# A change to a kernel

A Trainium2 kernel in raw Bass. Each change is traced through the code before it is run; then its result is given, and at the end why.

## The inputs

From the reference program:

~~~python
D_MODEL = 1024
BATCH = 1
SEQ = 512
DEPTH = 2
CTX_LEN = 256
GRID_W = 64
Q_BLOCK = 128
ROPE_THETA = 10000.0
EPS = 1e-6
F_GROUPS = 4
F_GROUP_DIM = 128
F_WIDTH = F_GROUPS * F_GROUP_DIM
MLA_HEADS = 8
MLA_Q_RANK = 256
MLA_KV_RANK = 256
MLA_NOPE_DIM = 64
MLA_ROPE_DIM = 32
MLA_QK_DIM = MLA_NOPE_DIM + MLA_ROPE_DIM
MLA_V_DIM = 64
MLA_WIDTH = MLA_HEADS * MLA_V_DIM
GQA_HEADS = 8
GQA_KV_HEADS = 2
GQA_GROUP = GQA_HEADS // GQA_KV_HEADS
GQA_HEAD_DIM = 64
GQA_WIDTH = GQA_HEADS * GQA_HEAD_DIM
GQA_KV_WIDTH = GQA_KV_HEADS * GQA_HEAD_DIM
N_BRANCHES = 3
D_FF = 4 * D_MODEL
N_MOD = 6
KV_COLS = MLA_KV_RANK + MLA_ROPE_DIM + 2 * GQA_KV_WIDTH
KV_SPLITS = (MLA_KV_RANK, MLA_KV_RANK + MLA_ROPE_DIM, MLA_KV_RANK + MLA_ROPE_DIM + GQA_KV_WIDTH)
REST_SPLITS = (F_WIDTH, F_WIDTH + MLA_Q_RANK, F_WIDTH + MLA_Q_RANK + GQA_WIDTH)
IN_COLS = KV_COLS + F_WIDTH + MLA_Q_RANK + GQA_WIDTH + N_BRANCHES * D_MODEL
HEAD_DIM = 64
N_A_LAYERS = DEPTH // 2
MEM_HEADS = 4
def setup_inputs(seed=0):
    out = dict(first_inputs(seed))
    for name, value in second_inputs(seed + 1).items():
        if name != "x":
            out[name + "_2"] = value
    return out
def setup_inputs(seed=0):
    import zlib
    import numpy as np
    out = dict(_drawn_inputs(seed))
    spreads = {}
    factors = {'ctx': 7.273,
     'b_ada': 4.072,
     'b_gate': 8.0,
     'mla_q_g': 8.0,
     'mla_kv_g': 8.0,
     'w_uq': 6.29,
     'w_uk': 6.879,
     'gqa_q_g': 8.0,
     'gqa_k_g': 8.0,
     'a_norm_2': 3.991,
     'a_q_norm_2': 8.0,
     'a_k_norm_2': 7.757,
     'a_lambda_q1_2': 3.689,
     'a_subln_2': 7.095,
     'kv_norm_2': 8.0,
     'b_norm_2': 8.0,
     'mem_norm_2': 8.0,
     'mem_q_norm_2': 8.0,
     'mem_k_norm_2': 8.0}
    for name, (base, spread) in spreads.items():
        noise = np.random.default_rng([zlib.crc32(name.encode()), seed]).standard_normal(out[name].shape)
        drawn = base * np.exp(spread * noise) if base else spread * noise
        out[name] = __import__('jax').numpy.asarray(drawn.astype(out[name].dtype))
    for name, factor in factors.items():
        out[name] = (out[name] * factor).astype(out[name].dtype)
    return out
~~~

## The kernel

This version passes the check below. Parts that the changes do not touch are left out, as marked.

~~~python
from collections import namedtuple
from contextlib import ExitStack, contextmanager
import itertools
from math import sqrt
import numpy as np
import concourse.bass as bass
from concourse import mybir
F32 = mybir.dt.float32
F32R = mybir.dt.float32r
I32 = mybir.dt.int32
ALU = mybir.AluOpType
ACT = mybir.ActivationFunctionType
AX_X = mybir.AxisListType.X
ds = bass.ds
P = 128
D = 1024
KD = D // P
S, M = 512, 256
T = S + M
XT, CT, NT = S // P, M // P, T // P
DEPTH = 2
EPS = 1e-6
H = 8
NOPE, ROT, QK = 64, 32, 96
HD = 64
KVH = 2
KV_COLS = 256 + ROT + 2 * KVH * HD
F_COL = KV_COLS
CQ_COL = F_COL + 512
QG_COL = CQ_COL + 256
GATE_COL = QG_COL + 512
# ... lines 32 to 35 left out
HEADS = 2 * H
# ... lines 37 to 52 left out
        self.sem, self.n = sem, 0
class Chain:
    def __init__(self, sem):
        self.sem, self.base, self.k = sem, 0, 0
    def link(self, eng, ins):
        self.k += 1
        ins.then_inc(self.sem, 1)
        eng.wait_ge(self.sem, self.base + self.k)
# ... lines 61 to 78 left out
def build(nc, A, out):
    ctx = ExitStack()
    with ctx:
        def sb(name, *shape, dt=F32):
            return ctx.enter_context(nc.sbuf_tensor(name, [P, *shape], dt))
# ... lines 84 to 89 left out
        def signal(name):
            return Signal(ctx.enter_context(nc.semaphore(name)))
        @contextmanager
        def block(join=True):
# ... lines 94 to 96 left out
        X = placed("X", NT, D)
        HT = placed("HT", KD, T)
        ring = [placed(f"ring{s}", SLOT) for s in range(SLOTS)]
        U = placed("U", 34128)
        ident = sb("ident", P)
        rope = sb("rope", XT, 96)
        modc = sb("modc", DEPTH, 6 * KD, 2)
# ... lines 104 to 109 left out
        def view(at, *shape):
            n = int(np.prod(shape))
            v = U[:, at:at + n]
            if len(shape) == 2:
                return v.rearrange("p (a b) -> p a b", b=shape[1])
            if len(shape) == 3:
                return v.rearrange("p (a b c) -> p a b c", b=shape[1], c=shape[2])
            return v
        P1 = view(0, NT, GATE_COL)
# ... lines 119 to 133 left out
        ps = ctx.enter_context(nc.psum_tensor("ps", [P, 8, 512], F32))
# ... lines 135 to 140 left out
        mm_done = signal("mm_done")
        evac_done = signal("evac_done")
# ... lines 143 to 152 left out
        turn_done = signal("turn_done")
# ... lines 154 to 162 left out
        gb_loaded = signal("gb_loaded")
        gb_scaled = signal("gb_scaled")
        tile_gained = signal("tile_gained")
        x_loaded = signal("x_loaded")
# ... lines 167 to 172 stand in the diff
        mod_ready = signal("mod_ready")
        x_stored = signal("x_stored")
        x_back = signal("x_back")
        x_first = signal("x_first")
# ... lines 177 to 208 left out
        dve_chain = Chain(ctx.enter_context(nc.semaphore("dve_chain")))
        act_chain = Chain(ctx.enter_context(nc.semaphore("act_chain")))
        streams = []
        def stream(n, parts, issue):
            streams.append((n, parts, issue))
        def rows(w, k=KD):
            return w.rearrange("(k p) n -> p k n", k=k)
        def slot(s, k, n, at=0):
            return ring[s][:, at:at + k * n].rearrange("p (k n) -> p k n", n=n)
        def columns(w, k, width, base=0):
            def issue(sp, s, load):
                return [sp.dma_start(slot(s, k, width), rows(w, k)[:, :, ds(load * width + base, width)])]
            return issue
# ... lines 222 to 226 left out
                def _(act):
                    for k in range(KD):
                        act.activation(hi[:, k, 0:n], src[:, k, 0:n], ACT.Copy).then_inc(act_done.sem, 1)
                @b.vector
                def _(dve):
                    for k in range(KD):
                        dve.wait_ge(act_done.sem, act_done.n + k + 1)
                        last = dve.tensor_tensor(lo[:, k, 0:n], src[:, k, 0:n], hi[:, k, 0:n].bitcast(F32), ALU.subtract)
                    dve_chain.link(dve, last)
            act_done.n += KD
        def weight_parts(s, hi, width, k, n0, n1):
            def of(v):
                return v[:, 0:v.shape[1] // width * width].rearrange("p (k n) -> p k n", n=width)[:, k, n0:n1]
            return of(hi[s]), of(LO[s])
        at_stream = [0]
        def first_loads(sp, wait):
            if at_stream[0] < len(streams):
                _, _, issue = streams[at_stream[0]]
                for s in range(SLOTS):
# ... lines 246 to 252 stand in the diff
                @b.sync
                def _(sp):
                    for i in range(n // 2 - 1):
                        for s in range(SLOTS):
                            if macs:
                                macs.sp(sp, i * 2 + s)
                            sp.wait_ge(mm_done.sem, i * (2 * G) + mm_done.n + (s + 1) * G)
                            for d in issue(sp, s, i * 2 + s + 2):
                                d.then_inc(ring_full[s].sem, 16)
                    def free(s, then=None):
                        if macs:
                            macs.sp(sp, n - 2 + s)
                        if then:
                            then()
                        sp.wait_ge(mm_done.sem, mm_done.n + (n - 1 + s) * G)
                    if loads:
                        loads(sp, free)
# ... lines 270 to 272 left out
                def _(pe):
                    def body(i):
                        for s in range(SLOTS):
                            pe.wait_ge(ring_full[s].sem, i * (16 * parts) + ring_full[s].n + 16 * parts)
                            for g in range(G):
                                if ready and i == s == 0:
# ... lines 279 to 286 stand in the diff
                                    for k, (lhsT, rhs) in enumerate(pairs):
                                        piece = None
                                        if pieced:
                                            pieced(pe, i * 2 + s, g, m, k)
                                        if split and g == 0 and k % 6 == 0:
                                            piece = k // 6
                                        if piece is not None:
                                            pe.wait_ge(w_split[s].sem, i * split[3] + (w_split[s].n + piece + 1))
                                        last = pe.matmul(ps[0:lhsT.shape[1], bank, 0:cols], lhsT, rhs,
                                                         start=(k == 0), stop=(k == len(pairs) - 1))
                                last.then_inc(mm_done.sem, 1)
                    loop(n, body)
                evac(b, n)
                if split:
                    name, cols, hi, pieces, *more = split
                    scale = more[0] if more else (None, None)
                    cols = cols if isinstance(cols, tuple) else (cols, cols)
                    def splitter(eng):
                        def body(i):
                            for s in range(SLOTS):
                                if name[s] is None:
                                    continue
# ... lines 309 to 314 stand in the diff
                                        by = gains[:, scale[s], q * KD // pieces:(q + 1) * KD // pieces]
                                        w3 = w.rearrange("p (k n) -> p k n", k=KD // pieces)
                                        dve_chain.link(eng, eng.tensor_tensor(w3, w3, bc(by, 2, cols[s] // KD), ALU.mult))
                                    if name[s] == "vector":
                                        eng.tensor_copy(h, w).then_inc(w_rounded[s].sem, 1)
                                    elif name[s] == "gpsimd":
                                        eng.tensor_tensor(h, w, one, ALU.mult).then_inc(w_rounded[s].sem, 1)
                                    eng.wait_ge(w_rounded[s].sem, i * pieces + (w_rounded[s].n + q + 1))
# ... lines 323 to 330 stand in the diff
                    if "vector" in name:
                        b.vector(splitter)
                    else:
                        b.gpsimd(splitter)
                    for s in range(SLOTS):
                        w_rounded[s].n += pieces * n // 2
                        w_split[s].n += pieces * n // 2
            for s in range(SLOTS):
                ring_full[s].n += 16 * parts * (n // 2)
            mm_done.n += n * G
            evac_done.n += n * G
# ... lines 342 to 348 stand in the diff
            with block(False) as b:
                @b.sync
                def _(sp):
                    sp.dma_start(ident[:, :], A["ident"]).then_inc(bias_loaded.sem, 16)
                    for l in range(DEPTH):
# ... lines 354 to 361 stand in the diff
                    cc = stat[:, 0:16].rearrange("p (k c) -> p k c", c=2)
                    with nc.allow_non_contiguous_dma("columns of the conditionings"):
                        act.dma_start(cc[:, :, 0:1], A["c"].rearrange("a (k p) -> p k a", p=P)).then_inc(c_loaded.sem, 16)
                        act.dma_start(cc[:, :, 1:2], A["c_ctx"].rearrange("(k p a) -> p k a", p=P, a=1)).then_inc(c_loaded.sem, 16)
                    act.wait_ge(c_loaded.sem, 32)
                    act.activation(stat[:, 16:32], stat[:, 0:16], ACT.Silu).then_inc(sil_ready.sem, 1)
                @b.gpsimd
                def _(pool):
                    for sg in credited:
                        pool.sem_inc(sg.sem, CREDIT)
                @b.vector
                def _(dve):
                    dve.memset(cst[:, 0:1], EPS)
                    dve.memset(cst[:, 1:2], 1.0)
                    for i in range(2):
                        for j in range(2):
                            dve.memset(pick[:, i, j:j + 1], 1.0 if i == j else 0.0)
# ... lines 379 to 385 stand in the diff
                    pe.wait_ge(bias_loaded.sem, 48)
                    for l in range(DEPTH):
# ... lines 388 to 394 stand in the diff
                    turned = ps[:, 7, 0:DEPTH * 6 * KD].rearrange("p (l j) -> p l j", l=DEPTH)
                    for c in range(2):
                        for part in range(6):
# ... lines 398 to 424 stand in the diff
        MAC_ROW = view(33216, 512)
        class Macs:
            done = 0
            def __init__(self, units, conds, bank, first=0):
                self.units, self.conds, self.bank, self.first = units, conds, bank, first
                self.base = Macs.done
                Macs.done += len(units)
                self.rows = {u: sum(p % 3 == 2 for _, p, _ in units[:u]) for u in range(len(units) + 1)}
                self.row_base = mac_stored.n // 16
                mac_stored.n += 16 * self.rows[len(units)]
# ... lines 435 to 437 left out
            def store(self, sp, u):
                l, part, half = self.units[u]
                if part % 3 == 2:
                    sp.wait_ge(mac_taken.sem, self.base + u + 1)
                    col = part * D + half * 512
                    sp.dma_start(mod_d[l][:, col:col + 512], MAC_ROW[0:2, :]).then_inc(mac_stored.sem, 16)
            def sp(self, sp, slot_index):
# ... lines 445 to 453 left out
                if u is not None:
                    l, part, half = self.units[u]
                    if part % 3 == 2:
                        col = part * D + half * 512
                        sp.wait_ge(mac_stored.sem, 16 * (self.row_base + self.rows[u]))
                        for r in range(2):
                            sp.dma_start(MAC_ROW[r:r + 1, :], A["b_ada"][l:l + 1, col:col + 512]).then_inc(mac_bias.sem, 16)
# ... lines 461 to 463 left out
            def load(self, sp, u, q):
                l, part, half = self.units[u]
# ... lines 466 to 468 left out
                col = part * D + half * 512
                sp.dma_start(MAC_W[q % 2], A["w_ada"][l][2 * q * P:2 * (q + 1) * P, col:col + 512].rearrange(
                    "(k p) n -> p k n", p=P)).then_inc(mac_loaded[q % 2].sem, 16)
            def pieces(self, dve, slot_index, q0, q1):
# ... lines 473 to 507 left out
            def take(self, dve, slot_index):
# ... lines 509 to 511 left out
                l, part, half = self.units[u]
                dve.wait_ge(mac_summed.sem, self.base + u + 1)
                if part % 3 == 2:
                    dve.wait_ge(mac_bias.sem, 32 * (self.row_base + self.rows[u + 1]))
                    dve.tensor_tensor(MAC_ROW[0:2, :], ps[0:2, self.bank, :], MAC_ROW[0:2, :], ALU.add).then_inc(mac_taken.sem, 1)
                else:
# ... lines 518 to 520 left out
                    dve.tensor_tensor(m, m, sums, ALU.add).then_inc(mac_taken.sem, 1)
            def all_taken(self, eng):
                eng.wait_ge(mac_taken.sem, self.base + len(self.units))
        def small(l, b):
                @b.sync
                def _(sp):
                    with nc.allow_non_contiguous_dma("columns of small parameters"):
                        for part in range(2):
                            sp.dma_start(bgate[:, part, :], A["b_gate"][l].rearrange("(j p) -> p j", p=P)).then_inc(loaded.sem, 16)
# ... lines 530 to 560 left out
        def spread(dve, p, t, eps, j, square=False):
# ... lines 562 to 568 left out
            dve.tensor_scalar(v, spread_of, eps, None, ALU.add).then_inc(var_ready.sem, 1)
# ... lines 570 to 577 left out
        def gain_bias(dve, t):
            x = X[:, t, :]
            dve_chain.link(dve, dve.scalar_tensor_tensor(x, x, MV[:, t, 0:1], GB_ROWS[:, 0, :], ALU.subtract, ALU.mult))
            dve.scalar_tensor_tensor(x, x, RSTD[:, t:t + 1], GB_ROWS[:, 1, :], ALU.mult, ALU.add).then_inc(tile_gained.sem, 1)
            dve.wait_ge(tile_gained.sem, tile_gained.n + t + 1)
        def turn_tile(pe, p, n, xn, bank):
            pe.wait_ge(xn_ready.sem, p.xn + n + 1)
            if n >= 2:
                pe.wait_ge(turn_taken.sem, p.taken + n - 1)
# ... lines 587 to 597 stand in the diff
            last.then_inc(turn_taken.sem, 1)
        def round_tile(act, p, t, n=None):
            tokens = slice(t * P, (t + 1) * P)
            act.wait_ge(turn_taken.sem, p.taken + (t if n is None else n) + 1)
            act.activation(HT_HI[:, :, tokens], HT[:, :, tokens], ACT.Copy).then_inc(hi_ready.sem, 1)
        def gain_tile(act, p, n, t, bank):
            tokens = slice(t * P, (t + 1) * P)
            act.wait_ge(turn_done.sem, p.turned + n + 1)
            for k in range(KD):
                last = act.activation(HT[:, k, tokens], ps[:, bank + k // 4, k % 4 * P:(k % 4 + 1) * P], ACT.Identity,
                                      scale=gains[:, int(t >= XT), k:k + 1])
            last.then_inc(turn_taken.sem, 1)
        def rest_tile(pool, p, t, n=None):
            tokens = slice(t * P, (t + 1) * P)
            pool.wait_ge(hi_ready.sem, p.hi + (t if n is None else n) + 1)
            pool.tensor_tensor(HT_LO[:, :, tokens], HT[:, :, tokens], HT_HI[:, :, tokens].bitcast(F32),
                               ALU.subtract).then_inc(ht_ready.sem, 1)
# ... lines 615 to 623 stand in the diff
                    for t in range(NT):
                        if t == 0:
                            dve.wait_ge(x_loaded.sem, 16)
                        if t == XT:
                            dve.wait_ge(ctx_loaded.sem, 16)
                        spread(dve, p, t, EPS, t)
                        dve.tensor_scalar(XNS[:, t, :], X[:, t, :], MV[:, t, 0:1], RSTD[:, t:t + 1],
                                          ALU.subtract, ALU.mult).then_inc(xn_ready.sem, 1)
                @b.scalar
# ... lines 633 to 653 stand in the diff
                    for t in range(NT):
                        rest_tile(pool, p, t)
# ... lines 656 to 664 stand in the diff
                                                                           *weight_parts(s, PROJECT_W, width, k, 0, width))])]
            def evac(b, n):
                @b.scalar
                def _(act):
                    def body(i):
                        for s in range(2):
                            for g in range(nt):
                                d = s * nt + g
                                act.wait_ge(mm_done.sem, i * (2 * nt) + mm_done.n + d + 1)
# ... lines 674 to 681 stand in the diff
        AB = [view(at_ft + 4 * T + 2 * P + i * 2 * S, 2, S) for i in range(2)]
        TRIG = view(at_ft + 4 * T, 2, P)
        def fourier_loads(now):
            sp = nc.sync
            sp.wait_ge(xn_ready.sem, now.xn + NT)
# ... lines 687 to 690 left out
        def fourier(nt):
            groups = [(0, XT, S, 1, f) for f in range(4)] + [(XT, CT, M, S // M, f) for f in range(4) if nt > XT]
            N = len(groups)
# ... lines 694 to 697 left out
            with block() as b:
                @b.sync
                def _(sp):
                    sp.wait_ge(hi_stored.sem, hi_stored.n)
                @b.tensor
                def _(pe):
                    def sums(i):
                        t0, n, toks, step, f = groups[i]
                        for trig in range(2):
# ... lines 707 to 713 left out
                            last.then_inc(mm_done.sem, 1)
                    def transform(i):
# ... lines 716 to 720 left out
                        last.then_inc(mm_done.sem, 1)
# ... lines 722 to 730 left out
                def _(act):
                    def sums(i):
                        t0, n, toks, step, f = groups[i]
                        half = toks // 2
                        for trig in range(2):
                            src, to = ps[:, 2 * (i % 2) + trig], AB[i % 2][:, trig]
                            act.wait_ge(mm_done.sem, mm_done.n + sums_at(i, trig))
# ... lines 738 to 740 left out
                    def transform(i):
                        t0, n, toks, step, f = groups[i]
                        act.wait_ge(mm_done.sem, mm_done.n + transform_at(i))
# ... lines 744 to 828 left out
        def transposes(jobs, stores=()):
            with block() as b:
                @b.tensor
                def _(pe):
                    for n, (srcs, evs) in enumerate(jobs):
                        pe.wait_ge(evac_done.sem, evac_done.n + n - 3)
                        for i, src in enumerate(srcs):
                            w = src.shape[1]
                            last = pe.transpose(ps[0:w, 2 * (n % 4) + i // 4, (i % 4) * P:(i % 4 + 1) * P], src,
                                                ident[:, :])
                        last.then_inc(mm_done.sem, 1)
                @b.scalar
                def _(act):
                    for n, (srcs, evs) in enumerate(jobs):
                        act.wait_ge(mm_done.sem, mm_done.n + n + 1)
                        if before := sum(a < n and a % 2 == n % 2 for a, _, _ in stores):
                            act.wait_ge(tile_stored[n % 2].sem, tile_stored[n % 2].n + 16 * before)
# ... lines 846 to 852 left out
                def _(sp):
                    for after, dram, sbuf in stores:
                        sp.wait_ge(evac_done.sem, evac_done.n + after + 1)
                        sp.dma_start(dram, sbuf).then_inc(tile_stored[after % 2].sem, 16)
                    if stores:
                        for i in range(2):
                            sp.wait_ge(tile_stored[i].sem, tile_stored[i].n + 16 * sum(a % 2 == i for a, _, _ in stores))
# ... lines 860 to 863 left out
        def latents(nt, nq):
            jobs = []
            for j in range(4):
                n, col = (nt, j * P) if j < 2 else (nq, CQ_COL + (j - 2) * P)
# ... lines 868 to 874 left out
        def up(nt, nq):
# ... lines 876 to 886 left out
            with block(False) as b:
                @b.tensor
                def _(pe):
                    for s in range(2):
                        pe.wait_ge(ring_full[s].sem, ring_full[s].n + 16 * parts)
                    for g, (pairs, cols, _, _) in enumerate(groups):
                        pe.wait_ge(evac_done.sem, evac_done.n + g - 7)
                        for k, (lhsT, rhs) in enumerate(pairs):
                            last = pe.matmul(ps[:, g % 8, 0:cols], lhsT, rhs, start=(k == 0), stop=(k == 1))
                        last.then_inc(mm_done.sem, 1)
                @b.scalar
                def _(act):
                    for g, (pairs, cols, dst, gain) in enumerate(groups):
                        act.wait_ge(mm_done.sem, mm_done.n + g + 1)
                        src = ps[:, g % 8, 0:cols]
                        if len(dst.shape) == 3:
                            src = src.rearrange("p (h d) -> p h d", d=NOPE)
                        (act.activation(dst, src, ACT.Copy) if gain is None else
                         act.activation(dst, src, ACT.Copy, scale=gain)).then_inc(evac_done.sem, 1)
                @b.sync
                def _(sp):
                    sp.wait_ge(mm_done.sem, mm_done.n + len(groups))
                    for d in streams[at_stream[0]][2](sp, 0, 0):
                        d.then_inc(ring_full[0].sem, 16)
# ... lines 911 to 928 left out
                def _(pool):
                    kr = P1[:, 0:nt, KR_COL:KR_COL + ROT]
                    for h in range(H):
                        last = pool.tensor_copy(KF[:, 0:nt, h, NOPE:QK], kr)
                    last.then_inc(ones_ready.sem, 1)
# ... lines 934 to 939 left out
        HB = 3
        PART = KD * 96
        homes = [("X", 0), ("X", 4 * T), ("U", at_ft + 4 * T)]
        QH, QL, KH, KL = [[rounded_view(f"{name}{i}", where, at + n * T, T) for i, (where, at) in enumerate(homes)]
# ... lines 944 to 951 left out
        NM = view(at_pr + 3072, 2, NT)
        NMT = rounded_view("max_rows", "U", at_pr + 3072 + 16, P)
        RX = [P1[:, 2 * i:2 * i + 2, 0:256] for i in range(2)]
        RC = [view(at_pr + 2560 + i * 256, 1, 256) for i in range(2)]
# ... lines 956 to 959 left out
        def past(eng, sg, base, n):
            if n > 0:
                eng.wait_ge(sg.sem, base + n)
        def attend(l, nq):
            ctx = nq == NT
# ... lines 965 to 974 left out
            pieces = {h: (["q", "k", "rest"] if new_keys(h) else ["q", "rest"] if ctx else ["q"]) for h in range(HEADS)}
# ... lines 976 to 1018 left out
            with block(False) as b:
                @b.sync
                def _(sp):
                    for h in range(HEADS):
                        past(sp, n_taken, nt_0, h + 1)
                        sp.dma_start(row(h)[:, 0:nq * P].rearrange("a (t q) -> a t q", q=P).bitcast(F32),
                                     NMT[0:nq, :].bitcast(F32)).then_inc(row_loaded.sem, 16)
                        if H < h <= H + 4:
                            past(sp, pv_done, pv_0, H * UH)
                            hi_again(sp, 2 * (h - H - 1))
                @b.tensor
                def _(pe):
                    def piece(h, i):
# ... lines 1032 to 1121 left out
                def _(act):
                    def piece(h, i):
# ... lines 1124 to 1126 left out
                        for what, tiles, at in piece_parts(h, i):
                            c0, c1 = tiles[0] * P, (tiles[-1] + 1) * P
                            src = ps[0:w, 4, at:at + c1 - c0]
                            dst = QH[h % HB] if what == "q" else KH[kbuf(h)]
# ... lines 1131 to 1145 left out
                    def inverse_sums(h, part):
                        r = h % 2 * HD
                        ones = slice(HD - r, P - r)
                        bank, rec, n = ((5 + h % 2, RX, S), (7, RC, M))[part]
# ... lines 1150 to 1168 left out
                def _(dve):
# ... lines 1170 to 1186 left out
                    def maximum(h, m):
                        dve.wait_ge(m_ready.sem, m_0 + h * MM + m + 1)
                        if m < XT:
                            src = ps[:, 0:2, :].rearrange("p a b -> p (a b)")[:, 0:T]
                            dst = NM[:, h % 2, m:m + 1]
                        else:
                            src, dst = ps[:, 0:2, 0:M], NM[:, h % 2, XT:NT]
# ... lines 1194 to 1204 left out
                    def output(h, part):
                        r = h % 2 * HD
                        v, ones = slice(r, r + HD), slice(HD - r, P - r)
                        bank, rec, c0, c1 = ((5 + h % 2, RX, 0, S), (7, RC, S, T))[part]
# ... lines 1209 to 1304 left out
                sp.dma_start(X[:, XT:NT, :], A["ctx"].rearrange("a (t p) d -> p (a t) d", p=P)).then_inc(x_back.sem, 16)
# ... lines 1306 to 1316 left out
        def gated(l, nq, macs):
            halves = [(0, 512), (512, T)] if nq == NT else [(0, 512)]
            G, N, H2 = 3 * len(halves), KD, 2 * KD
# ... lines 1320 to 1344 left out
            def mms(s, g, d, u):
# ... lines 1346 to 1356 left out
            def pieced(pe, u, g, m, k):
# ... lines 1358 to 1364 left out
            def evac(b, n):
# ... lines 1366 to 1427 left out
            def ready(pe, g):
# ... lines 1429 to 1432 left out
            def loads(sp, free):
# ... lines 1434 to 1471 left out
        def mix_norm(l, nq, G, macs):
# ... lines 1473 to 1480 left out
            with block(False) as b:
# ... lines 1482 to 1563 left out
                def _(pool):
# ... lines 1565 to 1567 left out
                    for q in range(W_PIECES):
                        piece = slice(q * WN // W_PIECES, (q + 1) * WN // W_PIECES)
# ... lines 1570 to 1591 left out
        CH = 4
        CHUNKS = DFF // (CH * P)
        WN = KD * CH * P
        W_PIECES = 8
# ... lines 1596 to 1605 left out
        def w2_chunk(sp, l, s, c, halves=1):
# ... lines 1607 to 1611 left out
        def mlp(l, nq, mix, wo_done_at):
# ... lines 1613 to 1615 left out
            G, Z = CH * nh, 2 * nq
# ... lines 1617 to 1669 left out
                    def _(sp):
                        sp.dma_start(x_d, X[:, 0:XT, :]).then_inc(x_stored.sem, 16)
# ... lines 1672 to 1892 left out
        MK = [X[:, XT:NT, 0:512], view(18432, CT, 512)]
# ... lines 1894 to 1970 left out
        def project2(tiles, width, src, dst, w_hi=None, join=True, ready=None, bank=0, behind=None, beside=None,
                     gain=None, by=("vector", "vector"), between=None):
            n0 = len(tiles)
            def mms(s, g, d):
                t = tiles[g]
                tokens = slice(t * P, (t + 1) * P)
                if w_hi:
                    pairs = [p for k in range(KD) for p in parts(part_of(src[0], k, tokens), part_of(src[1], k, tokens),
                                                                *weight_parts(s, w_hi, width, k, 0, width))]
                else:
                    pairs = [(src[:, k, tokens], slot(s, KD, width)[:, k, :]) for k in range(KD)]
                return [(bank + d, width, pairs)]
# ... lines 1983 to 1997 left out
        def features(tiles, src, dst, func, w_hi, by="vector", beside=None, hi=None, lo=None, scale=1.0, join=True, gain=None,
                     ready=None, behind=None):
            def mms(s, g, d):
                return [(d, S, [p for k in range(KD) for p in parts(
                    *weight_parts(s, w_hi, tiles * P, k, g * P, (g + 1) * P), part_of(src[0], k, slice(0, S)), part_of(src[1], k, slice(0, S)))])]
# ... lines 2003 to 2016 left out
                    def _(pool):
                        for g in range(2 * tiles):
                            pool.wait_ge(evac_done.sem, evac_done.n + g + 1)
                            pool.tensor_tensor(lo[:, g, :], dst[:, g, :], hi[g][:, :].bitcast(F32), ALU.subtract)
# ... lines 2021 to 2079 left out
        class Out:
# ... lines 2081 to 2102 left out
            def products(self, pe, i, t, k):
                tokens = slice(t * P, (t + 1) * P)
# ... lines 2105 to 2120 left out
                    def _(sp):
                        first_loads(sp, lambda i: sp.wait_ge(mm_done.sem, mm_done.n + (i + 1) * XT))
                    @b.scalar
                    def _(act):
                        self.round(act, 1)
# ... lines 2126 to 2151 left out
        class Entry:
# ... lines 2153 to 2159 left out
            def bank(self, t):
# ... lines 2161 to 2170 left out
            def place(self, act, t):
                act.wait_ge(turn_done.sem, self.p.turned + t + 1)
                tokens = slice(t * P, (t + 1) * P)
# ... lines 2174 to 2187 left out
            def rest(self, pool, t):
                pool.wait_ge(turn_taken.sem, self.p.taken + t + 1)
                tokens = slice(t * P, (t + 1) * P)
# ... lines 2191 to 2243 left out
        def softmaxes(l, qm, out):
# ... lines 2245 to 2320 left out
            with block(False) as b:
# ... lines 2322 to 2333 left out
                def _(pe):
                    def piece(c, i):
                        n = 2 * c + i
                        past(pe, j_split, js_0, n)
                        for t in range(CT if i and jobs[c].mem else XT):
                            last = pe.transpose(ps[0:HD, 3, t * P:(t + 1) * P], k_cols(c, t) if i else q_cols(c, t), ident[:, :])
                        last.then_inc(j_ready.sem, 1)
# ... lines 2341 to 2422 left out
                def _(act):
                    def piece(c, i):
                        act.wait_ge(j_ready.sem, j_0 + 2 * c + i + 1)
                        n = M if i and jobs[c].mem else S
                        src, x = ps[0:HD, 3, 0:n], c % LINES
                        act.activation((kh if i else qh)[x][0:HD, 0:n], src, ACT.Copy)
                        again = kl[x][0:HD, 0:n] if i else qh[x][HD:P, 0:n]
                        act.activation(again, src, ACT.Copy).then_inc(j_rounded.sem, 1)
# ... lines 2431 to 2479 left out
                def _(dve):
# ... lines 2481 to 2487 left out
                    def reduce(c, m):
                        dve.wait_ge(m_ready.sem, m_0 + max_at[c] + m + 1)
                        if jobs[c].mem:
                            src = ps[:, 0, :].rearrange("p (a b) -> p a b", b=M)
                            dst = NM2[:, c % 2, 2 * m:2 * m + 2]
                        else:
                            src, dst = ps[:, 0, 0:(m + 1) * P], NM2[:, c % 2, m:m + 1]
# ... lines 2495 to 2824 left out
        def second_block():
            def ready(pe, g):
                if g == 0:
                    pe.wait_ge(z_taken.sem, z_taken.n)
                pe.wait_ge(ht_ready.sem, now.ht + CT + g + 1)
# ... lines 2830 to 2834 left out
            def behind(dve, slot_index):
# ... lines 2836 to 2843 left out
            def beside(act, slot_index, g):
                if slot_index == 6 and g == 2:
                    differential.root(act)
# ... lines 2847 to 2867 left out
            def behind(dve, slot_index):
# ... lines 2869 to 2875 left out
            def beside(act, g):
                if g == 1:
                    norms.root(act)
            heads_normed.n += 1
            features(3, split_b, Q6, ACT.Copy, B_W, beside=beside, hi=Q6H, lo=Q6L, scale=HD ** -0.5, gain=3, join=False,
                     behind=behind)
# ... lines 2882 to 2886 left out
        def values_and_entry(entry):
            def ready(pe, g):
# ... lines 2889 to 2891 left out
            def between(pe, n):
                if n in (6, 7):
                    entry.turn(pe, n - 2)
            def behind(dve, slot_index):
                if slot_index == 1:
                    entry.norm(dve, XT + 1)
            def beside(act, slot_index, g):
                if slot_index == 1 and g == 3:
                    root(act, entry.p, XT + 1, XT + 1)
                    entry.place(act, XT)
# ... lines 2902 to 2913 left out
                def _(pool):
                    entry.scaled(pool, 0)
                    for q in range(1, 4):
                        entry.scaled(pool, q)
                        entry.weights_rest(pool, q - 1)
                    entry.weights_rest(pool, 3)
                    for t in range(XT):
                        entry.rest(pool, t)
# ... lines 2922 to 2924 left out
                def _(act):
                    entry.place(act, XT + 1)
                @b.gpsimd
                def _(pool):
                    for t in range(XT, NT):
                        entry.rest(pool, t)
        def memory_and_queries(split_b, entry):
            def mms(s, g, d):
# ... lines 2933 to 2937 left out
                tokens = slice(g * P, (g + 1) * P)
# ... lines 2939 to 2941 left out
            def evac(b, n):
                @b.scalar
                def _(act):
                    for s in range(2):
                        for g in range(4):
                            act.wait_ge(mm_done.sem, mm_done.n + s * 4 + g + 1)
                            dst = QM2[:, g, :] if s else MK[1][:, g % 2, g // 2 * 256:g // 2 * 256 + 256]
                            act.activation(dst, ps[:, g, 0:256], ACT.Copy).then_inc(evac_done.sem, 1)
            def ready(pe, g):
# ... lines 2951 to 2958 left out
        def normed_heads(tiles, src, dst, w_hi, memory):
# ... lines 2960 to 2962 left out
                def _(dve):
                    dve.wait_ge(evac_done.sem, evac_done.n)
                    norms.squares(dve, range(2))
                    norms.means(dve)
                    norms.normed(dve)
                    norms.gained(dve)
                    dve.sem_inc(heads_normed.sem, 1)
            heads_normed.n += 1
            def beside(act, g):
                if g == 4:
                    norms.root(act)
            with block(False) as b:
                @b.scalar
                def _(act):
                    act.wait_ge(ring_full[0].sem, ring_full[0].n + 16)
                    for q in range(4):
# ... lines 2979 to 2985 stand in the diff
            stream(2, 2, up_issue(l))
            stream(8, 6, gates_issue(l))
        stream(8, 1, columns(A["a_w_in_2"][0], KD, 320))
        stream(2, 1, columns(A["mem_w_kv_2"][0], KD, 256))
        stream(2, 1, columns(A["a_w_in_2"][0], KD, 512, A_IN - D))
        stream(2, 1, columns(A["a_w_out_2"][0], KD, 512))
        def memory_issue(sp, s, load):
            if s == 0:
                return [sp.dma_start(slot(0, KD, 512), rows(A["mem_w_kv_2"][1]))]
            return [sp.dma_start(slot(1, KD, 256), rows(A["b_w_in_2"][0])[:, :, SB_H * HD:SB_H * HD + MEM_W])]
        stream(2, 1, columns(A["w_kv_shared_2"], KD, 384, SB_H * HD))
        stream(2, 1, columns(A["w_kv_shared_2"], KD, 384))
        stream(2, 1, memory_issue)
        stream(2, 1, columns(A["b_w_in_2"][0], KD, 384))
        stream(2, 1, columns(A["b_w_in_2"][0], KD, 512, B_IN - D))
        stream(2, 1, columns(A["b_w_out_2"][0], KD, 512))
        start()
        now = first_ht()
        for l in range(DEPTH):
# ... lines 3005 to 3012 stand in the diff
            fourier(nq)
            latents(NT, nq)
            up(NT, nq)
            attend(l, nq)
            macs = Macs([(l, part, half) for part in (2, 3, 4, 5) for half in range(2)], 1 if last else 2, 7)
            G = gated(l, nq, macs)
            mix, wo_done_at = mix_norm(l, nq, G, macs)
            now = mlp(l, nq, mix, wo_done_at)
        second_block()
        with block() as b:
            @b.sync
            def _(sp):
                sp.dma_start(out.rearrange("a (t p) d -> p (a t) d", p=P), X[:, 0:XT, :]).then_inc(stored.sem, 16)
                sp.wait_ge(stored.sem, stored.n + 16)
# ... lines 3027 to 3065 left out
~~~

## The check

Each version is built for the chip and then run in the instruction-level simulator with its race detector on. The run must end, and the outputs must be finite and agree with the reference within bounds. A version can fail by a data race, a semaphore race, a deadlock, NaN or inf, wrong values, a read of memory that it has not written, or a refusal by the build. The simulator fills memory that was never written with NaN and refuses most reads of bytes that still belong to an earlier tile.

## Change 1, to the kernel above

~~~diff
--- before.py
+++ after.py
@@ -167,6 +167,8 @@
         ctx_loaded = signal("ctx_loaded")
         c_loaded = signal("c_loaded")
         bias_loaded = signal("bias_loaded")
+        ada_loaded = [signal(f"ada_loaded{c}") for c in range(4)]
+        half_placed = signal("half_placed")
         sil_ready = signal("sil_ready")
         bias_turned = signal("bias_turned")
         mod_turned = signal("mod_turned")
@@ -246,7 +248,7 @@
                     wait(s)
                     for d in issue(sp, s, s):
                         d.then_inc(ring_full[s].sem, 16)
-        def gemm(G, mms, evac, depth, split=None, join=True, ready=None, loads=None, macs=None, behind=None, between=None, pieced=None):
+        def gemm(G, mms, evac, depth, split=None, join=True, ready=None, loads=None, macs=None, behind=None, between=None, pieced=None, beside=None):
             n, parts, issue = streams[at_stream[0]]
             at_stream[0] += 1
             with block(join) as b:
@@ -279,8 +281,8 @@
                                     ready(pe, g)
                                 if between:
                                     between(pe, (i * 2 + s) * G + g)
-                                if macs and g == (2 if G == 3 else 1):
-                                    macs.pe(pe, i * 2 + s - 1)
+                                if macs and g == (2 if pieced else 1):
+                                    macs.pe(pe, i * 2 + s - (1 if pieced else 2))
                                 pe.wait_ge(evac_done.sem, i * (2 * G) + evac_done.n + s * G + g + 1 - depth)
                                 unit = (i * 2 + s,) if pieced else ()
                                 for m, (bank, cols, pairs) in enumerate(mms(s, g, (s * G + g) % depth, *unit)):
@@ -309,6 +311,8 @@
                                 one = cst[:, 1:2].to_broadcast([P, cols[s] // pieces])
                                 eng.wait_ge(ring_full[s].sem, i * (16 * parts) + ring_full[s].n + 16 * parts)
                                 for q in range(pieces):
+                                    if beside:
+                                        beside(eng, i * 2 + s, q)
                                     piece = slice(q * cols[s] // pieces, (q + 1) * cols[s] // pieces)
                                     w, h = ring[s][:, piece], hi[s][:, piece]
                                     if scale[s] is not None:
@@ -323,8 +327,8 @@
                                     eng.tensor_tensor(LO[s][:, piece], w, h.bitcast(F32),
                                                       ALU.subtract).then_inc(w_split[s].sem, 1)
                                 if macs and name[s] == "vector":
-                                    macs.take(eng, i * 2 + s - 1)
-                                    macs.pieces(eng, i * 2 + s, 0, 4)
+                                    macs.take(eng, i * 2 + s - 2)
+                                    macs.pieces(eng, i * 2 + s - 1, 0, 4)
                                 if behind:
                                     behind(eng, i * 2 + s)
                         loop(n, body)
@@ -342,7 +346,7 @@
         def loop(n, body):
             for i in range(n // 2):
                 body(i)
-        MODROW = U[0:2, 6 * D:8 * D]
+        ADA_W = [view(at, KD, 512) for at in (8448, 12544, 4096, 0)]
         BIAS = view(8 * D, DEPTH, P)
         sil = stat[:, 16:32].rearrange("p (k c) -> p k c", c=2)
         def start():
@@ -354,8 +358,12 @@
                         sp.dma_start(BIAS[0:6 * KD, l, :], A["b_ada"][l].rearrange("(j p) -> j p", p=P)
                                      ).then_inc(bias_loaded.sem, 16)
                     sp.dma_start(X[:, 0:XT, :], A["x"].rearrange("a (t p) d -> p (a t) d", p=P)).then_inc(x_loaded.sem, 16)
+                    for c in range(4):
+                        if c == 2:
+                            sp.dma_start(X[:, XT:NT, :], A["ctx"].rearrange("a (t p) d -> p (a t) d", p=P)
+                                         ).then_inc(ctx_loaded.sem, 16)
+                        sp.dma_start(ADA_W[c], rows(A["w_ada"][0])[:, :, c * 512:(c + 1) * 512]).then_inc(ada_loaded[c].sem, 16)
                     first_loads(sp, lambda s: None)
-                    sp.dma_start(X[:, XT:NT, :], A["ctx"].rearrange("a (t p) d -> p (a t) d", p=P)).then_inc(ctx_loaded.sem, 16)
                     sp.dma_start(rope[:, :, :], A["rope"].rearrange("(t p) c -> p t c", p=P)).then_inc(loaded.sem, 16)
                 @b.scalar
                 def _(act):
@@ -379,7 +387,7 @@
             loaded.n += 16
             for sg in credited:
                 sg.n += CREDIT
-        def ada_first():
+        def ada_biases():
             with block(False) as b:
                 @b.tensor
                 def _(pe):
@@ -388,7 +396,6 @@
                         last = pe.transpose(ps[:, 7, l * 6 * KD:(l + 1) * 6 * KD], BIAS[0:6 * KD, l, :],
                                             ident[0:6 * KD, 0:6 * KD])
                     last.then_inc(bias_turned.sem, 1)
-                    pe.wait_ge(sil_ready.sem, 1)
                 @b.vector
                 def _(dve):
                     dve.wait_ge(bias_turned.sem, 1)
@@ -398,27 +405,25 @@
                             js = slice(part * KD, (part + 1) * KD)
                             last = dve.tensor_scalar(modc[:, :, js, c], turned[:, :, js], float(part % 3 == 1), None, ALU.add)
                     dve_chain.link(dve, last)
-            def mms(s, g, d):
-                return [(5 + d, 512, [(sil[:, k, :], slot(s, KD, 512)[:, k, :]) for k in range(KD)])]
-            def evac(b, n):
-                @b.vector
-                def _(dve):
-                    for c in range(n):
-                        dve.wait_ge(mm_done.sem, mm_done.n + c + 1)
-                        dve.tensor_copy(MODROW[:, c * 512:(c + 1) * 512], ps[0:2, 5 + c % 2, :]).then_inc(evac_done.sem, 1)
-            gemm(1, mms, evac, 2, None, False)
+        def ada_first(p):
             with block(False) as b:
                 @b.tensor
                 def _(pe):
-                    pe.wait_ge(evac_done.sem, evac_done.n)
-                    for j in range(2 * KD):
-                        t = pe.transpose(ps[:, 7, 2 * j:2 * j + 2], MODROW[:, j * P:(j + 1) * P], ident[0:2, 0:2])
-                    t.then_inc(mod_turned.sem, 1)
+                    pe.wait_ge(sil_ready.sem, 1)
+                    for c in range(4):
+                        if c >= 2:
+                            turn_tile(pe, p, c - 2, XNS[:, c - 2, :], 2 * (c % 2))
+                        pe.wait_ge(ada_loaded[c].sem, 16)
+                        for j in range(4 * c, 4 * c + 4):
+                            for k in range(KD):
+                                last = pe.matmul(ps[:, 5, 2 * j:2 * j + 2], ADA_W[c][:, k, j % 4 * P:(j % 4 + 1) * P],
+                                                 sil[:, k, :], start=(k == 0), stop=(k == KD - 1))
+                    last.then_inc(mod_turned.sem, 1)
                 @b.vector
                 def _(dve):
                     dve.wait_ge(mod_turned.sem, 1)
                     m = modc[:, 0, 0:2 * KD, :]
-                    dve.tensor_tensor(m, m, ps[:, 7, 0:4 * KD].rearrange("p (a b) -> p a b", b=2),
+                    dve.tensor_tensor(m, m, ps[:, 5, 0:4 * KD].rearrange("p (a b) -> p a b", b=2),
                                       ALU.add).then_inc(mod_ready.sem, 1)
         MAC_W = [view(30144 + i * 1024, 2, 512) for i in range(2)]
         MAC_ACC = view(32192, 2, 512)
@@ -587,11 +592,11 @@
             for k in range(KD):
                 last = pe.transpose(ps[:, bank + k // 4, k % 4 * P:(k % 4 + 1) * P], xn[:, k * P:(k + 1) * P], ident[:, :])
             last.then_inc(turn_done.sem, 1)
-        def place_tile(act, p, l, part, t, bank):
+        def place_tile(act, p, l, part, t, bank, n=KD):
             who = 0 if t < XT else 1
             tokens = slice(t * P, (t + 1) * P)
             act.wait_ge(turn_done.sem, p.turned + t + 1)
-            for k in range(KD):
+            for k in range(n):
                 last = act.activation(HT[:, k, tokens], ps[:, bank + k // 4, k % 4 * P:(k % 4 + 1) * P], ACT.Identity,
                                       scale=modc[:, l, (part + 1) * KD + k, who:who + 1],
                                       bias=modc[:, l, part * KD + k, who:who + 1])
@@ -615,9 +620,11 @@
         def store_hi(sp, p):
             sp.wait_ge(hi_ready.sem, p.hi + NT)
             sp.dma_start(hi_d, HT_HI[:, :, :].bitcast(F32)).then_inc(hi_stored.sem, 16)
-        XNS = view(0, NT, D)
+        XNS = view(27984, NT, D)
+        HALF = KD // 2
         def first_ht():
             p = tile_pass(NT, NT)
+            ada_biases()
             with block(False) as b:
                 @b.vector
                 def _(dve):
@@ -633,21 +640,18 @@
                 def _(act):
                     for t in range(NT):
                         root(act, p, t, t)
-            ada_first()
+            ada_first(p)
             with block(False) as b:
                 small(0, b)
                 @b.sync
                 def _(sp):
                     store_hi(sp, p)
-                @b.tensor
-                def _(pe):
-                    for t in range(NT):
-                        turn_tile(pe, p, t, XNS[:, t, :], 2 * (t % 2))
                 @b.scalar
                 def _(act):
                     act.wait_ge(mod_ready.sem, 1)
                     for t in range(NT):
-                        place_tile(act, p, 0, 0, t, 2 * (t % 2))
+                        place_tile(act, p, 0, 0, t, 2 * (t % 2), HALF)
+                        act.wait_ge(half_placed.sem, t + 1)
                         round_tile(act, p, t)
                 @b.gpsimd
                 def _(pool):
@@ -656,9 +660,27 @@
             loaded.n += 96
             hi_stored.n += 16
             return p
+        def place_half(dve, p, t):
+            who = 0 if t < XT else 1
+            tokens = slice(t * P, (t + 1) * P)
+            dve.wait_ge(turn_done.sem, p.turned + t + 1)
+            for k in range(HALF, KD):
+                last = dve.tensor_scalar(HT[:, k, tokens], ps[:, 2 * (t % 2) + k // 4, k % 4 * P:(k % 4 + 1) * P],
+                                         modc[:, 0, KD + k, who:who + 1], modc[:, 0, k, who:who + 1], ALU.mult, ALU.add)
+            last.then_inc(half_placed.sem, 1)
+        def half_beside(p):
+            before = {0: (0,), 1: (1,), 3: (2,)}
+            def piece(dve, u, q):
+                if u == 0:
+                    for t in before.get(q, ()):
+                        place_half(dve, p, t)
+                if u == 1 and q == 0:
+                    for t in range(3, NT):
+                        place_half(dve, p, t)
+            return piece
         HT_HI = rounded_view("ht_hi", "U", at_ot, KD, T)
         PROJECT_W = [rounded_view(f"project_w_hi{s}", "U", at_xn + D + s * KD * 320, KD * 320) for s in range(SLOTS)]
-        def project(nt, width, col, dst, join=True, ready=None, macs=None):
+        def project(nt, width, col, dst, join=True, ready=None, macs=None, beside=None):
             def mms(s, g, d):
                 tokens = slice(g * P, (g + 1) * P)
                 return [(4 + d, width, [p for k in range(KD) for p in parts(HT_HI[:, k, tokens], HT_LO[:, k, tokens],
@@ -674,8 +696,11 @@
                                 act.activation(dst[:, g, ds(i * (2 * width) + col + s * width, width)],
                                                ps[:, 4 + d % 4, 0:width], ACT.Copy).then_inc(evac_done.sem, 1)
                     loop(n, body)
-            gemm(nt, mms, evac, 4, (("vector", "vector"), KD * width, PROJECT_W, 4), join, ready, None, macs)
+            gemm(nt, mms, evac, 4, (("vector", "vector"), KD * width, PROJECT_W, 4), join, ready, None, macs, beside=beside)
             if macs:
+                macs.pe(nc.tensor, 2)
+                macs.take(nc.vector, 2)
+                macs.pieces(nc.vector, 3, 0, 4)
                 macs.pe(nc.tensor, 3)
                 macs.take(nc.vector, 3)
                 macs.all_taken(nc.tensor)
@@ -2979,7 +3004,6 @@
                         piece = slice(q * tiles * 2 * P, (q + 1) * tiles * 2 * P)
                         act.activation(w_hi[0][:, piece], ring[0][:, piece], ACT.Copy).then_inc(w_rounded[0].sem, 1)
             features(tiles, src, dst, ACT.Silu, w_hi, ("rest", "gpsimd"), beside, join=False)
-        stream(4, 1, columns(A["w_ada"][0], KD, 512))
         for l in range(DEPTH):
             stream(2, 1, columns(A["w_in"][l], KD, KV_COLS // 2))
             stream(4, 1, columns(A["w_in"][l], KD, REST // 4, KV_COLS))
@@ -3005,8 +3029,10 @@
             last = l == DEPTH - 1
             nq = XT if last else NT
             def ready(pe, g):
+                if l == 0 and g + 2 < NT:
+                    turn_tile(pe, now, g + 2, XNS[:, g + 2, :], 2 * (g % 2))
                 pe.wait_ge(ht_ready.sem, now.ht + g + 1)
-            project(NT, KV_COLS // 2, 0, P1, False, ready)
+            project(NT, KV_COLS // 2, 0, P1, False, ready, None, half_beside(now) if l == 0 else None)
             early = Macs([(1, part, half) for part in (0, 1) for half in range(2)], 2, 0) if l == 0 else None
             fourier_loads(now)
             project(nq, REST // 4, KV_COLS, P1, False, macs=early)
~~~

### Trace

1. Hunks in order.
 - Signals: `ada_loaded[0..3]` and `half_placed` are added.
 - `gemm`: gains `beside`, called per piece in the splitter; the `macs.pe`, `macs.take` and `macs.pieces` indices move later by one unit when not `pieced`.
 - `MODROW` gives way to `ADA_W` at U columns 8448, 12544, 4096 and 0; `start` loads them, with ctx before c=2.
 - `ada_first` is split into `ada_biases` (bank 7) and `ada_first(p)`, which writes bank 5 and turns tiles 0 and 1.
 - `place_tile` gets `n`; `XNS` moves to U 27984.
 - `first_ht`: the PE turn loop is removed, and ACT places k 0..3 and waits `half_placed`.
 - `place_half` and `half_beside`: DVE places k 4..7 inside project 1.
 - `project` passes `beside` and gets a longer macs tail. The `w_ada` stream goes. `ready` turns tiles 2..5 on PE.

2. U space. `XNS` is 6*1024 = 6144 columns, 27984..34128, exactly the end of U. Each `ADA_W` is 8*512 = 4096: 0..4096, 4096..8192, 8448..12544, 12544..16640. `BIAS` holds 8192..8448. No overlap among these. `P1` is 6*1824 = 10944 and overlaps `ADA_W`, but ACT evacuates into P1 only after `mm_done` of project 1, and those matmuls follow the ada matmuls on PE. `HT_HI` is written after `mod_ready`, hence after `mod_turned`. The bases `at_ot` and `at_xn` are left out, so an overlap of their views with 27984 cannot be judged.

3. Do the early macs overwrite `XNS` (MAC_W at 30144) while PE reads it? They belong to project 2. The sync loads for that stream follow waits on project 1's `mm_done`: G=6 for slot 0. Tile 5 is turned at g=3, before that group's matmul, and PE finishes in order. Closed as far as the printed waits go.

4. Ada matmuls. `lhsT` is [128,128] of ADA_W and `rhs` is `sil[:, k, :]`, two columns, into `ps[:, 5, 2j:2j+2]`, j=0..15: 32 columns of one bank. Each j finishes its eight k before the next `start`, so a clear of bits harms no open group. Legal, and waits on `sil_ready` and `ada_loaded[c]` stand before the reads.

5. Deadlock? PE turns 0 and 1 in `ada_first`. Project 1, g=0: turn 2 needs `turn_taken` 1 from ACT; then `ht_ready` 1 needs `half_placed` 1 from DVE at u=0, q=0. DVE at q=3 needs turn 2, already issued. Slot 1, q=0 needs turns 3, 4 and 5, issued at g=1, 2, 3 of slot 0. Group 3 needs evac count 3+1-4 = 0. Group 4 needs one evac, which ACT reaches after its six tiles, and turn 5 is out by then. The chain moves; no cycle.

6. PSUM banks of the turned tiles. `turn_tile` writes `bank + k // 4` with bank `2 * (n % 2)`: tile 0 in banks 0 and 1, tile 1 in 2 and 3, tile 2 again in 0 and 1. ACT now reads k 0..3, so bank 0 or 2. DVE reads k 4..7, bank 1 or 3. ACT and DVE are in different banks, so they do not collide with each other.

7. Does PE wait for both readers before reusing a pair? The only reuse wait is `pe.wait_ge(turn_taken.sem, p.taken + n - 1)`. The increment is `last.then_inc(turn_taken.sem, 1)` at the end of `place_tile`, thus ACT's half alone. DVE's half increments `half_placed`, on which only ACT waits, and that wait stands after `place_tile`'s increment for the same tile.

8. Trip g=0, n=2: PE has waited `ring_full` and then `turn_taken` >= 1, which ACT raises after reading bank 0. DVE's `place_half(0)` reads bank 1 at u=0, q=0. `ready` runs `turn_tile` before its own `ht_ready` wait, and the `w_split` waits come later, in the k loop. Could another path order them? ACT's tile 0 increment precedes `act.wait_ge(half_placed.sem, 1)`, so no. PE transposes for k 4..7 of tile 2 write bank 1 with nothing placing DVE's four reads of it first.

9. Middle trips. g=1, n=3: DVE's tile 1 read comes before split piece 1, and PE waited all four `w_split` pieces in group 0 (24 pairs, k%6==0). Ordered. g=2, n=4: `place_half(2)` is before piece 3. Ordered. g=3, n=5: the prior reader is `place_half(3)`, at u=1, q=0. PE has `ht_ready` for tiles 0..2 and `turn_taken` >= 4, the latter from ACT after only `half_placed` 3. Again unordered, on bank 3. The Trainium skill, on PSUM, says TensorE and VectorE in one bank and quadrant at once is an error and must be guarded by semaphore.

10. A second place on DVE: `ada_first` ends with `dve.tensor_tensor(m, m, ...).then_inc(mod_ready.sem, 1)`, and DVE has no printed wait on `mod_ready`. `place_half(0)` then reads `modc[:, 0, KD + k, ...]` as pointer scalars after waiting `ring_full` and `turn_done` 1, which tile 0's turn raised before `mod_turned`. The VectorE page of the Trainium skill says the drain does not make a same-engine read-after-write safe and that a [P,1] scalar operand is read stale. Lines 530 to 560 of `small` are left out and might hold other DVE work, but no printed line orders this read.

11. Other operands: `tensor_scalar` with two fp32 [P,1] scalars, PSUM in and SBUF out, is legal. HT halves by ACT and DVE are disjoint in k; round and rest follow `half_placed` and `turn_taken`. The macs tail covers units 2 and 3 once more; bodies partly left out, with nothing printed against it.

12. Ranking: the missing order between DVE's reads of banks 1 and 3 and PE's transposes of tiles 2 and 5 holds by the semaphore graph on every schedule; the unwaited `modc` read is the same class and is met slightly earlier on DVE. Values might come out right by timing, but a race detector looks at order. The forecast is a data race.

Verdict before the run: it fails with a data race (chance of passing: 5 in 100).

### Result

The version failed with a data race.

~~~text
RaceCondition: Single-core race (core 0)
READ(modc) without proper synchronization with prior op WRITE(modc) which is DVE instruction #73, but this READ is only synchronized with DVE instructions through #71.
Prior Instruction I-539 : DVE TensorTensor wait:S[mod_turned]>=1 out=[dt.float32@modc_set:[[192, 128], [1, 32]]] in=[dt.float32@modc_set:[[192, 128], [1, 32]], dt.float32@ps_set+2560:[[4096, 128], [1, 32]]] op=AluOpType.add  update:S[mod_ready]++1
Current Instruction I-996 : DVE TensorScalarPtr wait:S[turn_done]>=1 out=[dt.float32@HT_set+3072:[[6144, 128], [1, 128]]] in=[dt.float32@ps_set+512:[[4096, 128], [1, 128]], dt.float32@modc_set+24:[[192, 128], [1, 1]], dt.float32@modc_set+8:[[192, 128], [1, 1]]] op0=AluOpType.mult reverse0=False op1=AluOpType.add reverse1=False apply_transpose=False is_tensor_scalar_addr=False is_scalar_tensor_tensor=False is_tensor_tensor_scan=False negate_second_output=False 
~~~

## Trying a fix

Step 10 found it: write I-539 (DVE #73) raises `mod_ready`; read I-996, `modc_set+24` and `+8` for k=4 of tile 0, is synchronized only through #71. `place_half` needs `mod_ready`. Steps 7 to 9's slip also needs a PE wait on `half_placed` before a bank pair's reuse.

~~~diff
--- before.py
+++ after.py
@@ -662,4 +662,5 @@
             return p
         def place_half(dve, p, t):
+            dve.wait_ge(mod_ready.sem, 1)
             who = 0 if t < XT else 1
             tokens = slice(t * P, (t + 1) * P)
@@ -3031,4 +3032,5 @@
             def ready(pe, g):
                 if l == 0 and g + 2 < NT:
+                    pe.wait_ge(half_placed.sem, g + 1)
                     turn_tile(pe, now, g + 2, XNS[:, g + 2, :], 2 * (g % 2))
                 pe.wait_ge(ht_ready.sem, now.ht + g + 1)
~~~

Waiting for `mod_ready` orders both scalar reads behind I-539. Before turning tile g + 2, PE now waits until DVE has placed tile g, which covers banks 1 and 3. Counts 1 to 4 need only turns already issued and, for the fourth, the first load of slot 1, so no cycle appears. The remaining risk is `XNS` at 27984 against views with unprinted bases, and the moved Macs units; neither shows a printed fault. Chance of passing: 82 in 100.

The patched version passed the check.

The pass confirms that the two waits together satisfy the check; the patched version was not run on a chip. No run took either hunk alone, so the PSUM hunk is not proven. The patch cures the fault. With it, turn 5 also waits for slot 1's load.

The forecast's "need only turns already issued" is false: counts 1 to 4 also need `mod_ready` and slot 0's load. At g=1 and 2 the PE wait adds no order.

## Why change 1 failed

Program order on DVE does not order a read behind a write: the VectorE page of the Trainium skill asks for a semaphore. In the printed lines before the change only ACT read the sums that this write leaves in `modc` in this pass, behind `act.wait_ge(mod_ready.sem, 1)`.

A chip can be harmed: the skill measured stale [P,1] scalars in back-to-back DVE instructions. An intervening DVE instruction, perhaps in left-out `small`, would hide it (not run).

The trace in hindsight. The forecast before the first run was right. Step 10 decided it: it names the write, the unwaited scalar read and the rule, and the message confirms this pair.

Step 11 is false in "the macs tail covers units 2 and 3 once more": with `i * 2 + s - 2` the loop passes at most 3-2 = 1 to `pe` and `take`, and `i * 2 + s - 1` at most 2 to `pieces`, so the tail supplies 2 and 3 (3 for `pieces`) for the first time.

The PSUM fault of steps 7 to 9 stands in the failing version's code but was not reported, and no run had it alone. The patched version lacks it, through `pe.wait_ge(half_placed.sem, g + 1)`.

Step 1 is false in a detail: only the `macs.pe` index depends on `pieced`; the diff moves the `macs.take` and `macs.pieces` indices in the splitter without that test.

Steps 2, 3, 10 and 11 leaned partly on left-out lines.

To carry over. When work moves to the engine that produced one of its operands, check that some wait orders the read behind the completion of that write, above all for a [P,1] scalar. When a PSUM tile's evacuation is split over two engines, check that the waits before reuse, taken together, cover both readers.
